# A change to a kernel

A Trainium2 kernel in Tile for eight cores. Each change is traced through the code before it is run; then its result is given, and at the end why.

## The inputs

From the reference program:

~~~python
D_MODEL = 1024
BATCH = 1
SEQ = 1024
DEPTH = 1
GRID_W = 64
CTX_LEN = 256
N_MOD = 6
D_MIX = D_MODEL
D_REC = D_MIX // 2
REC_HEADS = 8
REC_HEAD_DIM = D_REC // REC_HEADS
CONV_W = 4
LRU_C = 8.0
D_POOL = D_MIX // 4
POOL_WINDOWS = (2, 4, 8, 16)
POOL_GROUP = D_POOL // len(POOL_WINDOWS)
D_FOUR = D_MIX - D_REC - D_POOL
FOUR_HEADS = 4
FOUR_HEAD_DIM = D_FOUR // FOUR_HEADS
D_IN = 2 * D_REC + D_POOL + D_FOUR
N_GROUPS = 4
EXPERTS_PER_GROUP = 4
N_EXPERTS = N_GROUPS * EXPERTS_PER_GROUP
TOP_K_EXPERT = 2
D_EXPERT = 512
EPS = 1e-6
kernel_name = 'hybrid_rglru_pool_fourier_hmoe_dit'
~~~

The reference program's inputs, by name, type and shape, before any split over the cores:

~~~text
x: bfloat16 [1, 1024, 1024]
c: bfloat16 [1, 1024]
ctx: bfloat16 [1, 256, 1024]
c_ctx: bfloat16 [1024]
mod_w: bfloat16 [1, 1024, 6144]
mod_b: bfloat16 [1, 6144]
norm_mix_g: bfloat16 [1, 1024]
norm_ffn_g: bfloat16 [1, 1024]
w_in: bfloat16 [1, 1024, 1536]
conv_w: bfloat16 [1, 4, 512]
conv_b: bfloat16 [1, 512]
rec_gate_a_w: bfloat16 [1, 2, 8, 64, 64]
rec_gate_a_b: bfloat16 [1, 2, 512]
rec_gate_x_w: bfloat16 [1, 2, 8, 64, 64]
rec_gate_x_b: bfloat16 [1, 2, 512]
rec_lambda: bfloat16 [1, 2, 512]
pool_w: bfloat16 [1, 4, 64, 64]
pool_scale: bfloat16 [1, 256]
fourier_w: bfloat16 [1, 4, 64, 64]
w_out: bfloat16 [1, 1024, 1024]
router_group_w: bfloat16 [1, 1024, 4]
router_group_b: bfloat16 [1, 4]
router_expert_w: bfloat16 [1, 1024, 16]
router_expert_b: bfloat16 [1, 16]
expert_w_gate: bfloat16 [1, 16, 1024, 512]
expert_w_up: bfloat16 [1, 16, 1024, 512]
expert_w_down: bfloat16 [1, 16, 512, 1024]
final_norm_g: bfloat16 [1024]
~~~

## The kernel

This version passes the check below. Parts that the changes do not touch are left out, as marked.

~~~python
from contextlib import ExitStack
import numpy as np
import concourse.bass as bass
from concourse import mybir
ALL = ("core_a", "core_b", "hbm")
GRP = ("core_a", "core_b")
CAP = 64
def input_shard_spec():
    return {
        "x": (None, ALL, None),
        "ctx": (None, ALL, None),
        "c": (None, ALL),
        "c_ctx": (ALL,),
        "mod_w": (None, ALL, None),
        "conv_w": (None, None, ALL),
        "conv_b": (None, ALL),
        "rec_gate_a_w": (None, None, ALL, None, None),
        "rec_gate_a_b": (None, None, ALL),
        "rec_gate_x_w": (None, None, ALL, None, None),
        "rec_gate_x_b": (None, None, ALL),
        "rec_lambda": (None, None, ALL),
        "pool_w": (None, GRP, None, "hbm"),
        "pool_scale": (None, ALL),
        "fourier_w": (None, GRP, None, "hbm"),
        "expert_w_gate": (None, ALL, None, None),
        "expert_w_up": (None, ALL, None, None),
        "expert_w_down": (None, ALL, None, None),
    }
def _tables():
    p = np.arange(128)[:, None]
    k = np.arange(1024)[None, :]
    th = 2 * np.pi * ((k * p) % 1024) / 1024
    cosm = np.cos(th).reshape(128, 128, 8).transpose(0, 2, 1)
    sinm = np.sin(th).reshape(128, 128, 8).transpose(0, 2, 1)
    trig = np.stack([cosm, sinm], axis=1)
    thi = trig.astype(np.float16)
    trig = np.stack([thi, (trig - thi).astype(np.float16)], axis=1)
    d = np.arange(64)
    ph = 2 * np.pi * ((d[:, None] * d[None, :]) % 64) / 64
    dq = np.zeros((64, 8, 2, 64), np.float32)
    for q in range(8):
        ang = ph + 2 * np.pi * q / 8
        dq[:, q, 0] = np.cos(ang)
        dq[:, q, 1] = -np.sin(ang)
    bm = np.zeros((4, 1024, 1024), np.float32)
    ic = np.zeros((4, 1024), np.float32)
    for g, w in enumerate((2, 4, 8, 16)):
        def band(n):
            t = np.arange(n)
            lo = np.clip(t - w // 2, 0, n)
            hi = np.clip(t + (w - w // 2), 0, n)
            return ((t[:, None] >= lo[None, :]) & (t[:, None] < hi[None, :])).astype(np.float32), hi - lo
        rb, rc = band(16)
        cb, ccn = band(64)
        cnt = (rc[:, None] * ccn[None, :]).reshape(1024).astype(np.float32)
        bm[g] = np.einsum("ab,cd->acbd", rb, cb).reshape(1024, 1024) - np.diag(cnt)
        ic[g] = 1.0 / cnt
    return trig, dq, bm, ic
def kernel(tc, ins, outs):
    nc = tc.nc
    BF, F32, F16 = mybir.dt.bfloat16, mybir.dt.float32, mybir.dt.float16
    A, OP, AX = mybir.ActivationFunctionType, mybir.AluOpType, mybir.AxisListType
    G8 = [list(range(8))]
# ... lines 64 to 72 left out
    t_iota = nc.inline_tensor(
        np.tile(np.arange(CAP, dtype=np.float32), (128, 16)).astype(bfnp), name="t_iota")
    pid = nc.sync.partition_id()
    grp = pid // 2
    mm = nc.tensor.matmul
    V, S, P = nc.vector, nc.scalar, nc.gpsimd
    def act(out, in_, func=A.Copy, **kw):
        return S.activation(out=out, in_=in_, func=func, **kw)
    def exchange(out, in_, **kw):
        with tc.collective(replica_groups=G8, shared_outs=[out], sems=1) as cc:
            (r,) = cc.sems
            inc = cc.remote_dma_broadcast_einops(out, in_, remote_sem=r, **kw)
            cc.wait_inc(r, inc, acquire=[out])
        return cc
    def after(inst, *deps):
        for d in deps:
            if d is not None:
                tc.add_manual_dep(inst.ins, d.ins.name, mybir.DependencyInfo(
                    mybir.DependencyClass.Sync, mybir.DependencyReason.DATA), reason="order")
        return inst
    perm = tc.sbuf_pool(name="perm", bufs=1)
    psum = tc.psum_pool(name="ps", bufs=8)
    with perm as pp, psum as ps:
        def bank(shape=(128, 512), dt=F32, name="bk"):
            return ps.tile(list(shape), dt, name=name, tag="bk")
        idf = pp.tile([128, 128], F32, name="idf")
        idb = pp.tile([128, 128], BF, name="idb")
        onesf = pp.tile([128, 128], F32, name="onesf")
        onesb = pp.tile([128, 128], F16, name="onesb")
        mhalf = pp.tile([128, 16], F32, name="mhalf")
        vec = pp.tile([128, 128], F32, name="vec")
        wo = pp.tile([128, 8, 1024], BF, name="wo")
        wrf = pp.tile([128, 8, 20], F32, name="wrf")
        rbias = pp.tile([128, 20], F32, name="rbias")
        bcg = pp.tile([128, 1024], F32, name="bcg")
        bcr = pp.tile([128, 3, 1024], BF, name="bcr")
        bcv = [bcg[:], bcr[:, 0], bcr[:, 1], bcr[:, 2]]
        fgb = pp.tile([128, 1024], BF, name="fgb")
        xh = pp.tile([128, 1024], BF, name="xh")
        yrecv = pp.tile([128, 8, 2, 128], F16, name="yrecv")
        tri = pp.tile([128, 128], BF, name="tri")
        iota = pp.tile([128, 16, CAP], BF, name="iota")
        with tc.sbuf_pool(name="stA", bufs=1) as pa, ExitStack() as stack:
            mw = pp.tile([128, 6144], BF, name="mw", tag="t3")
            stg = pa.tile([64, 128], BF, name="stg")
            stb = pa.tile([32, 128], BF, name="stb")
            ch = pa.tile([32, 1024], BF, name="ch")
            cT = pa.tile([128, 2], BF, name="cT")
# ... lines 121 to 140 left out
            wi = pa.tile([128, 8, 128], BF, name="wi")
            wi2 = pa.tile([128, 8, 128], BF, name="wi2")
# ... lines 143 to 147 left out
            gab = pa.tile([128, 64], BF, name="gab")
            gxb = pa.tile([128, 64], BF, name="gxb")
            nc.sync.dma_start(out=gab[:], in_=ins["rec_gate_a_w"].rearrange("o d h i j -> (o d h i) j"))
            nc.sync.dma_start(out=gxb[:], in_=ins["rec_gate_x_w"].rearrange("o d h i j -> (o d h i) j"))
            pwf = pa.tile([128, 64], BF, name="pwf")
            nc.sync.dma_start(out=pwf[0:64, 0:32], in_=ins["fourier_w"][0, 0])
            nc.sync.dma_start(out=pwf[64:128, 0:32], in_=ins["pool_w"][0, 0])
            xTt = pp.tile([128, 2, 8, 4, 160], BF, name="xTt", tag="t1")
            xTa = [xTt[:, h] for h in range(2)]
            rcv1 = pa.tile([128, 8, 16, 2], F32, name="rcv1")
            rcv2 = pa.tile([128, 8, 32, 1], F32, name="rcv2")
            rbc = pa.tile([128, 8, 160], F32, name="rbc")
            cc = stack.enter_context(tc.collective(
                replica_groups=G8, shared_outs=[rcv1[:], xTt[:], rbc[:], rcv2[:], yrecv[:]], sems=6))
            slots = list(cc.sems)
            def xchg(out, in_, **kw):
                r = slots.pop(0)
                inc = cc.remote_dma_broadcast_einops(out, in_, remote_sem=r, **kw)
                trig = cc.last_trigger
                cc.wait_inc(r, inc, acquire=[out])
                return trig
            V.memset(onesf[:], 1.0)
            V.memset(onesb[:], 1.0)
            P.memset(mhalf[:], -0.5)
            c32 = pa.tile([128, 2], F32, name="c32")
            sc = pa.tile([128, 8], F32, name="sc")
# ... lines 174 to 176 left out
            cs = pa.tile([128, 2, 2], F16, name="cs")
            V.tensor_scalar(out=cs[:, :, 0], in0=sc[:, 2:4], scalar1=0.5, scalar2=None, op0=OP.mult)
            V.scalar_tensor_tensor(out=cs[:, :, 1], in0=sc[:, 2:4], scalar=0.5, in1=cs[:, :, 0], op0=OP.mult, op1=OP.subtract)
            def mod_part(rcv, ct0, nct, ncv, name):
                pm = bank((128, nct, ncv, 2), F32)
                for ct in range(nct):
                    mm(pm[:, ct], lhsT=mw[:, (ct0 + ct) * 128:(ct0 + ct + 1) * 128], rhs=cs[:, 0:ncv], start=True, stop=True)
                snd = pa.tile([128, nct, ncv], F32, name=name + "s", tag="snd")
                V.tensor_reduce(out=snd[:], in_=pm[:], axis=AX.X, op=OP.add)
                return xchg(rcv[:], snd[:], repeat="R p a c -> S p R a c")
            def mod_sum(rcv, ct0, nct, ncv, name):
                res = pa.tile([128, nct, ncv], F32, name=name)
                V.tensor_reduce(out=res[:], in_=rcv[:].rearrange("p r a c -> p a c r"), axis=AX.X, op=OP.add)
                V.tensor_tensor(out=res[:], in0=res[:],
                                in1=vec[:, ct0:ct0 + nct].unsqueeze(2).broadcast_to([128, nct, ncv]), op=OP.add)
                return res
            mod_part(rcv1, 0, 16, 2, "mod1")
            xl = [pa.tile([128, 4, 160], BF, name="xl%d" % h) for h in range(2)]
# ... lines 195 to 205 left out
            ss = pa.tile([128, 8], F32, name="ss")
            junk = pa.tile([128, 1024], BF, name="junk", tag="jk")
# ... lines 208 to 212 left out
            rdg = pa.tile([128, 160], F32, name="rdg", tag="rw")
# ... lines 214 to 218 left out
            rls = pa.tile([128, 160], F32, name="rls")
            V.tensor_copy(out=rls[:], in_=pr[:])
            trig_r = xchg(rbc[:], rls[:], repeat="R p f -> S p R f")
            chain = [trig_r, trig_r]
            def bulk(out, in_):
                d = after(nc.sync.dma_start(out=out, in_=in_), chain[-2])
                chain.append(d)
                return d
            bulk(mw[:, 2048:4096], ins["mod_w"][0, :, 2048:4096])
            bulk(mw[:, 4096:6144], ins["mod_w"][0, :, 4096:6144])
            dqt = pa.tile([64, 8, 2, 64], F32, name="dqt", tag="dq")
            bulk(dqt[:], t_dq[:, :])
            trg = pa.tile([128, 2, 2, 8, 128], F16, name="trg")
            bulk(trg[:, 0], t_trig[:, 0:2048])
            bulk(trg[:, 1], t_trig[:, 2048:4096])
            gli = pa.tile([128, 1024], F32, name="gli")
            gel, icb = gli[0:64, :], gli
            bulk(icb[64:96, :], t_ic[bass.ds(grp, 1), :].partition_broadcast(32))
            bmt = pa.tile([128, 8, 1024], BF, name="bmt", tag="t2")
# ... lines 238 to 242 left out
            wr = pa.tile([128, 8, 20], BF, name="wr")
            bulk(wr[:, :, 0:4], ins["router_group_w"][0].rearrange("(k p) e -> p k e", p=128))
            bulk(wr[:, :, 4:20], ins["router_expert_w"][0].rearrange("(k p) e -> p k e", p=128))
            rb = pa.tile([128, 20], BF, name="rb")
# ... lines 247 to 251 left out
            wu = pp.tile([128, 2, 8, 512], BF, name="wu")
            for e in range(2):
                for q in range(2):
                    bulk(wu[:, e, q * 4:q * 4 + 4], ins["expert_w_up"][0, e, q * 512:(q + 1) * 512].rearrange("(k p) h -> p k h", p=128))
            tp = bank((128, 64), BF)
            nc.tensor.transpose(tp[:], stg[:], idb[0:64, 0:64])
            V.tensor_copy(out=vec[:, 0:64], in_=tp[:])
# ... lines 259 to 262 left out
            sv = pa.tile([128, 16], F32, name="sv")
# ... lines 264 to 280 left out
            gs = pa.tile([128, 8, 2], F32, name="gs")
            V.scalar_tensor_tensor(out=gs[:], in0=mod1[:, 8:16], scalar=1.0,
                                   in1=vec[:, 48:56].unsqueeze(2).broadcast_to([128, 8, 2]), op0=OP.add, op1=OP.mult)
            whl = pa.tile([128, 2, 8, 128], F16, name="whl", tag="a1")
            whl2 = pa.tile([128, 2, 8, 128], F16, name="whl2", tag="a2")
            whc = pa.tile([128, 2, 8, 64], F16, name="whc", tag="a3")
# ... lines 287 to 291 left out
            sh = pa.tile([128, 8, 2, 2], F16, name="sh")
# ... lines 293 to 296 left out
            pz2 = [bank((128, 4, 128), F32) for _ in range(2)]
            def zmm(pz, mt, n, ks):
                for k in ks:
                    for h in range(2):
                        mm(pz[:], lhsT=(whl, whl2)[mt][:, h, k], rhs=xTa[k // 4][:, n * 4:n * 4 + 4, k % 4, 32:160],
                           start=(k == 0 and h == 0), stop=(k == 7 and h == 1))
            def zc(half):
                for k in range(half * 4, half * 4 + 4):
                    for h in range(2):
                        mm(pzc[:], lhsT=whc[:, h, k], rhs=xTa[half][:, :, k % 4, 0:32], start=(k == 0 and h == 0), stop=(k == 7 and h == 1))
# ... lines 307 to 314 left out
            zb = pa.tile([128, 2, 2], F32, name="zb")
            V.tensor_reduce(out=zb[:], in_=pb[:].rearrange("p m h c -> p m c h"), axis=AX.X, op=OP.add)
            mod_part(rcv2, 16, 32, 1, "mod2")
            wd = pp.tile([128, 2, 4, 1024], BF, name="wd", tag="t3")
# ... lines 319 to 321 left out
            pw32 = pa.tile([128, 32], F32, name="pw32")
            after(V.tensor_copy(out=pw32[:], in_=pwf[:, 0:32]), gs_i)
            Gr = pa.tile([128, 57, 64], F16, name="Gr")
            Gl = pa.tile([64, 57, 64], F16, name="Gl")
# ... lines 326 to 330 left out
            Gf = pa.tile([64, 32], F32, name="Gf")
# ... lines 332 to 339 left out
            wab = pa.tile([128, 2, 128], F32, name="wab")
# ... lines 341 to 344 left out
            nb = pa.tile([128, 2], F32, name="nb")
            zb2 = pa.tile([128, 2], F32, name="zb2")
# ... lines 347 to 349 left out
            zxc = pa.tile([64, 259], F32, name="zxc")
            zx = pa.tile([128, 515], F32, name="zx")
# ... lines 352 to 355 left out
            cb = pa.tile([128, 4], F32, name="cb")
# ... lines 357 to 360 left out
            u = pa.tile([128, 1280], F32, name="u")
            u2 = pa.tile([128, 512], F32, name="u2", tag="jk")
            def r4(ap):
                return ap.rearrange("p (r t) -> p r t", t=128)
            def conv(eng, dst, src, p0, n, bcol):
                np_ = slice(0, p0)
                eng.tensor_scalar(out=dst, in0=src[:, 0:n], scalar1=vec[np_, 66:67],
                                  scalar2=cb[np_, bcol:bcol + 1], op0=OP.mult, op1=OP.add)
                for t in range(1, 4):
                    eng.scalar_tensor_tensor(out=dst, in0=src[:, t:t + n], scalar=vec[np_, 66 + t:67 + t],
                                             in1=dst, op0=OP.mult, op1=OP.add)
# ... lines 372 to 383 left out
            zg = pa.tile([128, 1024], F32, name="zg")
# ... lines 385 to 387 left out
            CH = ((0, 256), (256, 512), (768, 512))
            thr = pa.tile([128, 1280], F32, name="thr", tag="a1")
            thx = pa.tile([128, 1280], F32, name="thx", tag="a2")
            av = pa.tile([128, 1280], F32, name="av", tag="a3")
# ... lines 392 to 404 left out
            zpf = pa.tile([128, 1024], F32, name="zpf")
# ... lines 406 to 414 left out
            ysend = pa.tile([128, 8, 2, 128], F16, name="ysend")
            yf32 = pa.tile([128, 1024], F32, name="yf32")
# ... lines 417 to 424 left out
            zst = pa.tile([128, 1024], F16, name="zst")
# ... lines 426 to 434 left out
            Tsb = pa.tile([128, 2, 8, 2, 32], F16, name="Tsb")
# ... lines 436 to 452 left out
            uw = pa.tile([128, 2, 8, 32], F16, name="uw")
# ... lines 454 to 466 left out
            gs2 = pa.tile([128, 8], F32, name="gs2")
            V.scalar_tensor_tensor(out=gs2[:], in0=mod2[:, 16:24, 0], scalar=1.0, in1=vec[:, 56:64], op0=OP.add, op1=OP.mult)
            m2h = pa.tile([128, 5, 8], F16, name="m2h")
            for vi, colv in enumerate((mod2[:, 0:8, 0], mod2[:, 8:16, 0], gs2[:], mod2[:, 24:32, 0])):
                P.tensor_copy(out=m2h[:, vi], in_=colv)
            P.tensor_tensor(out=m2h[:, 4], in0=mod2[:, 0:8, 0], in1=m2h[:, 0], op=OP.subtract)
            for vi in range(4):
                pv = [bank() for _ in range(2)]
                parts = (0, 4) if vi == 0 else (vi,)
                for k in range(8):
                    for pi, part in enumerate(parts):
                        mm(pv[k // 4][:, (k % 4) * 128:(k % 4 + 1) * 128], lhsT=m2h[:, part, k:k + 1].broadcast_to([128, 128]),
                           rhs=idb[:], start=(pi == 0), stop=(pi == len(parts) - 1))
                for n in range(2):
                    after(act(bcv[vi][:, n * 512:(n + 1) * 512], pv[n][:]), y_last)
            wr32 = pa.tile([128, 8, 20], F32, name="wr32", tag="rw")
            P.tensor_copy(out=wr32[:], in_=wr[:])
# ... lines 484 to 488 left out
            wg = pp.tile([128, 2, 8, 512], BF, name="wg", tag="t1")
            for e in range(2):
                for q in range(2):
                    bulk(wg[:, e, q * 4:q * 4 + 4], ins["expert_w_gate"][0, e, q * 512:(q + 1) * 512].rearrange("(k p) h -> p k h", p=128))
            for e in range(2):
                for q in range(2):
                    bulk(wd[:, e, q * 2:q * 2 + 2], ins["expert_w_down"][0, e, q * 256:(q + 1) * 256].rearrange("(k p) h -> p k h", p=128))
        with tc.sbuf_pool(name="stB", bufs=1) as pb_:
            x2 = pb_.tile([128, 1024], F32, name="x2")
            tmp = pb_.tile([128, 1024], F32, name="tmp")
            x2T = pb_.tile([128, 8, 128], F32, name="x2T")
            st_ = pb_.tile([128, 64], F32, name="st")
            junk2 = pb_.tile([128, 1024], F32, name="junk2")
            for n in range(2):
                sl = slice(n * 512, (n + 1) * 512)
                pm = bank()
                for r in range(8):
                    for h in range(2):
                        mm(pm[:], lhsT=yrecv[:, r, h], rhs=wo[:, r, sl], start=(r == 0 and h == 0), stop=(r == 7 and h == 1))
                V.tensor_tensor(out=tmp[:, sl], in0=pm[:], in1=bcv[0][:, sl], op=OP.mult)
                V.tensor_tensor(out=x2[:, sl], in0=tmp[:, sl], in1=xh[:, sl], op=OP.add)
                act(junk2[:, sl], x2[:, sl], A.Square, accum_out=st_[:, n:n + 1])
                pt = bank((128, 4, 128), F32)
                for k in range(4):
                    nc.tensor.transpose(pt[:, k], x2[:, n * 512 + k * 128:n * 512 + (k + 1) * 128], idf[:])
                act(x2T[:, n * 4:n * 4 + 4], pt[:])
            plg = bank((128, 20), F32)
            for k in range(8):
                mm(plg[:], lhsT=x2T[:, k], rhs=wrf[:, k], start=(k == 0), stop=(k == 7))
            V.tensor_tensor(out=st_[:, 2:3], in0=st_[:, 0:1], in1=st_[:, 1:2], op=OP.add)
            V.tensor_scalar(out=st_[:, 2:3], in0=st_[:, 2:3], scalar1=1.0 / 1024, scalar2=1e-6, op0=OP.mult, op1=OP.add)
            P.tensor_tensor(out=st_[:, 3:4], in0=st_[:, 2:3], in1=mhalf[:, 0:1], op=OP.pow)
            r2 = st_[:, 3:4]
            lg = pb_.tile([128, 20], F32, name="lg")
            V.scalar_tensor_tensor(out=lg[:], in0=plg[:], scalar=r2, in1=rbias[:], op0=OP.mult, op1=OP.add)
            hbf = pb_.tile([128, 1024], BF, name="hbf")
            V.scalar_tensor_tensor(out=junk2[:], in0=x2[:], scalar=r2, in1=bcv[2], op0=OP.mult, op1=OP.mult)
            V.tensor_tensor(out=hbf[:], in0=junk2[:], in1=bcv[1], op=OP.add)
            V.tensor_reduce(out=st_[:, 4:5], in_=lg[:, 0:4], axis=AX.X, op=OP.max)
            V.tensor_scalar(out=st_[:, 5:6], in0=st_[:, 4:5], scalar1=-1.0, scalar2=None, op0=OP.mult)
            eg = pb_.tile([128, 4], F32, name="eg")
            act(eg[:], lg[:, 0:4], A.Exp, bias=st_[:, 5:6], accum_out=st_[:, 6:7])
            V.reciprocal(out=st_[:, 7:8], in_=st_[:, 6:7])
            pen = pb_.tile([128, 4], F32, name="pen")
            V.tensor_scalar(out=pen[:], in0=lg[:, 0:4], scalar1=st_[:, 4:5], scalar2=None, op0=OP.is_lt)
            le = pb_.tile([128, 16], F32, name="le")
# ... lines 535 to 537 left out
            m8 = pb_.tile([128, 8], F32, name="m8")
            V.max(out=m8[:], in_=le[:])
            V.tensor_tensor(out=st_[:, 8:9], in0=m8[:, 0:1], in1=m8[:, 1:2], op=OP.subtract)
            act(st_[:, 9:10], st_[:, 8:9], A.Tanh, scale=0.5)
            V.tensor_scalar(out=st_[:, 10:11], in0=st_[:, 9:10], scalar1=st_[:, 7:8], scalar2=None, op0=OP.mult)
            V.scalar_tensor_tensor(out=st_[:, 11:12], in0=st_[:, 10:11], scalar=-1.0, in1=st_[:, 7:8], op0=OP.mult, op1=OP.add)
            V.tensor_scalar(out=st_[:, 12:13], in0=st_[:, 11:12], scalar1=0.5, scalar2=None, op0=OP.mult)
            sel = pb_.tile([128, 16], BF, name="sel")
            V.tensor_scalar(out=sel[:], in0=le[:], scalar1=m8[:, 1:2], scalar2=None, op0=OP.is_ge)
            gt1 = pb_.tile([128, 16], F32, name="gt1")
            gt2 = pb_.tile([128, 16], F32, name="gt2")
            V.tensor_scalar(out=gt1[:], in0=le[:], scalar1=m8[:, 0:1], scalar2=st_[:, 10:11], op0=OP.is_ge, op1=OP.mult)
            V.scalar_tensor_tensor(out=gt2[:], in0=sel[:], scalar=st_[:, 12:13], in1=gt1[:], op0=OP.mult, op1=OP.add)
            prk = bank((128, 16), F32)
            mm(prk[:], lhsT=tri[:], rhs=sel[:], start=True, stop=True)
            rk = pb_.tile([128, 16], BF, name="rk")
            msel = pb_.tile([128, 16], F32, name="msel")
            V.tensor_scalar(out=msel[:], in0=sel[:], scalar1=-1024.0, scalar2=1024.0, op0=OP.mult, op1=OP.add)
            V.tensor_tensor(out=rk[:], in0=prk[:], in1=msel[:], op=OP.add)
            Sm = pb_.tile([128, 16, CAP], BF, name="Sm")
            V.tensor_tensor(out=Sm[:], in0=iota[:], in1=rk[:].unsqueeze(2).broadcast_to([128, 16, CAP]), op=OP.is_equal)
            SG = pb_.tile([128, 2, 4, 8, 16], BF, name="SG")
            for j in range(2):
                P.tensor_tensor(out=SG[:, j].rearrange("p m r s -> p r m s"),
                                in0=Sm[:, j:16:2, :].rearrange("p r (m s) -> p r m s", s=16),
                                in1=gt2[:, j:16:2].unsqueeze(2).unsqueeze(3).broadcast_to([128, 8, 4, 16]), op=OP.mult)
            hdt = pb_.tile([128, 2, 8, 8, CAP], BF, name="hdt", tag="og")
            hd = [hdt[:, 0], hdt[:, 1]]
            hr = [pb_.tile([128, 8, 8, CAP], BF, name="hr%d" % j) for j in range(2)]
            for j in range(2):
                for d in range(8):
                    ph = bank((128, 8, CAP), F32)
                    mm(ph[:], lhsT=hbf[:, d * 128:(d + 1) * 128], rhs=Sm[:, j:16:2, :], start=True, stop=True)
                    if d % 2 == 0:
                        V.tensor_copy(out=hd[j][:, :, d], in_=ph[:])
                    else:
                        act(hd[j][:, :, d], ph[:])
                exchange(hr[j][:], hd[j], rearrange="R p S k f -> S p R k f")
            SGt = pb_.tile([128, 8, 128], BF, name="SGt")
            ptg = bank((128, 8, 128), BF)
            for j in range(2):
                for m in range(4):
                    nc.tensor.transpose(ptg[:, j * 4 + m], SG[:, j, m].rearrange("p r s -> p (r s)"), idb[:])
            V.tensor_copy(out=SGt[:], in_=ptg[:])
            yl = [pb_.tile([128, 4, 1024], BF, name="yl%d" % j) for j in range(2)]
            yb = [pb_.tile([128, 4, 1024], BF, name="yb%d" % j) for j in range(2)]
            for j in range(2):
                hid = pb_.tile([128, 4, 4, 8, 16], BF, name="hid", bufs=2)
                for t in range(4):
                    pgt = bank((128, 8, CAP), F32)
                    put = bank((128, 8, CAP), F32)
                    for w, dst in ((wg, pgt), (wu, put)):
                        for k in range(8):
                            mm(dst[:], lhsT=w[:, j, k, t * 128:(t + 1) * 128], rhs=hr[j][:, :, k], start=(k == 0), stop=(k == 7))
                    sg = pb_.tile([128, 8, CAP], F32, name="sg", bufs=2)
# ... lines 593 to 595 left out
                for m in range(4):
                    for n in range(2):
                        py = bank()
                        for t in range(4):
                            mm(py[:], lhsT=hid[:, t, m].rearrange("p r s -> p (r s)"), rhs=wd[:, j, t, n * 512:(n + 1) * 512], start=(t == 0), stop=(t == 3))
                        if n == 0:
                            V.tensor_copy(out=yl[j][:, m, 0:512], in_=py[:])
                        else:
                            act(yl[j][:, m, 512:1024], py[:])
                exchange(yb[j][:], yl[j][:], rearrange="R (S p) m f -> S (R p) m f")
            x3 = pb_.tile([128, 1024], F32, name="x3")
            ob = pb_.tile([128, 1024], BF, name="ob")
            for n in range(2):
                sl = slice(n * 512, (n + 1) * 512)
                pc = bank()
                for j in range(2):
                    for m in range(4):
                        mm(pc[:], lhsT=SGt[:, j * 4 + m], rhs=yb[j][:, m, sl], start=(j == 0 and m == 0), stop=(j == 1 and m == 3))
                V.tensor_tensor(out=tmp[:, sl], in0=pc[:], in1=bcv[3][:, sl], op=OP.mult)
                V.tensor_tensor(out=x3[:, sl], in0=tmp[:, sl], in1=x2[:, sl], op=OP.add)
                act(junk2[:, sl], x3[:, sl], A.Square, accum_out=st_[:, 20 + n:21 + n])
            V.tensor_tensor(out=st_[:, 22:23], in0=st_[:, 20:21], in1=st_[:, 21:22], op=OP.add)
            V.tensor_scalar(out=st_[:, 22:23], in0=st_[:, 22:23], scalar1=1.0 / 1024, scalar2=1e-6, op0=OP.mult, op1=OP.add)
            P.tensor_tensor(out=st_[:, 23:24], in0=st_[:, 22:23], in1=mhalf[:, 0:1], op=OP.pow)
            V.scalar_tensor_tensor(out=ob[:], in0=x3[:], scalar=st_[:, 23:24], in1=fgb[:], op0=OP.mult, op1=OP.mult)
            og = pb_.tile([128, 8, 1024], BF, name="og", tag="og")
            exchange(og[:], ob[:], repeat="R p f -> S p R f")
            nc.sync.dma_start(out=outs[0][0].rearrange("(r p) f -> p r f", p=128), in_=og[:])
~~~

## The check

Each version is built for the chip and then run in the instruction-level simulator with its race detector on. The run must end, and the outputs must be finite and agree with the reference within bounds. A version can fail by a data race, a semaphore race, a deadlock, NaN or inf, wrong values, a read of memory that it has not written, or a refusal by the build. The simulator fills memory that was never written with NaN and refuses most reads of bytes that still belong to an earlier tile. Tile gives a tile its slot at its first write; tiles of one tag take their slots in the order in which the code first writes them, while other ready work may be reordered; a deadlock over slots is found when the kernel is built.

## Change 1, to the kernel above

~~~diff
--- before.py
+++ after.py
@@ -22,9 +22,6 @@
         "pool_w": (None, GRP, None, "hbm"),
         "pool_scale": (None, ALL),
         "fourier_w": (None, GRP, None, "hbm"),
-        "expert_w_gate": (None, ALL, None, None),
-        "expert_w_up": (None, ALL, None, None),
-        "expert_w_down": (None, ALL, None, None),
     }
 def _tables():
     p = np.arange(128)[:, None]
@@ -58,7 +55,7 @@
     return trig, dq, bm, ic
 def kernel(tc, ins, outs):
     nc = tc.nc
-    BF, F32, F16 = mybir.dt.bfloat16, mybir.dt.float32, mybir.dt.float16
+    BF, F32, F16, I32 = mybir.dt.bfloat16, mybir.dt.float32, mybir.dt.float16, mybir.dt.int32
     A, OP, AX = mybir.ActivationFunctionType, mybir.AluOpType, mybir.AxisListType
     G8 = [list(range(8))]
     trig_np, dq_np, bm_np, ic_np = _tables()
@@ -104,12 +101,15 @@
         wo = pp.tile([128, 8, 1024], BF, name="wo")
         wrf = pp.tile([128, 8, 20], F32, name="wrf")
         rbias = pp.tile([128, 20], F32, name="rbias")
-        bcg = pp.tile([128, 1024], F32, name="bcg")
-        bcr = pp.tile([128, 3, 1024], BF, name="bcr")
-        bcv = [bcg[:], bcr[:, 0], bcr[:, 1], bcr[:, 2]]
+        bcg = pp.tile([128, 1024], BF, name="bcg")
+        bcr = pp.tile([128, 4, 1024], BF, name="bcr")
+        bcv = [bcg[:], bcr[:, 0], bcr[:, 1], bcr[:, 2], bcr[:, 3]]
         fgb = pp.tile([128, 1024], BF, name="fgb")
         xh = pp.tile([128, 1024], BF, name="xh")
         yrecv = pp.tile([128, 8, 2, 128], F16, name="yrecv")
+        xl = [pp.tile([128, 4, 160], BF, name="xl%d" % h) for h in range(2)]
+        xg = pp.tile([128, 1024], BF, name="xg")
+        g1c = pp.tile([128, 8], F32, name="g1c")
         tri = pp.tile([128, 128], BF, name="tri")
         iota = pp.tile([128, 16, CAP], BF, name="iota")
         with tc.sbuf_pool(name="stA", bufs=1) as pa, ExitStack() as stack:
@@ -191,7 +191,6 @@
                                 in1=vec[:, ct0:ct0 + nct].unsqueeze(2).broadcast_to([128, nct, ncv]), op=OP.add)
                 return res
             mod_part(rcv1, 0, 16, 2, "mod1")
-            xl = [pa.tile([128, 4, 160], BF, name="xl%d" % h) for h in range(2)]
             for h in range(2):
                 tpx = bank((128, 4, 160), BF)
                 for k in range(4):
@@ -252,7 +251,7 @@
             wu = pp.tile([128, 2, 8, 512], BF, name="wu")
             for e in range(2):
                 for q in range(2):
-                    bulk(wu[:, e, q * 4:q * 4 + 4], ins["expert_w_up"][0, e, q * 512:(q + 1) * 512].rearrange("(k p) h -> p k h", p=128))
+                    bulk(wu[:, e, q * 4:q * 4 + 4], ins["expert_w_up"][0, bass.ds(pid + 8 * e, 1), q * 512:(q + 1) * 512].rearrange("o (k p) h -> p (o k) h", p=128))
             tp = bank((128, 64), BF)
             nc.tensor.transpose(tp[:], stg[:], idb[0:64, 0:64])
             V.tensor_copy(out=vec[:, 0:64], in_=tp[:])
@@ -466,19 +465,19 @@
             mod2 = mod_sum(rcv2, 16, 32, 1, "mod2")
             gs2 = pa.tile([128, 8], F32, name="gs2")
             V.scalar_tensor_tensor(out=gs2[:], in0=mod2[:, 16:24, 0], scalar=1.0, in1=vec[:, 56:64], op0=OP.add, op1=OP.mult)
+            V.tensor_copy(out=g1c[:], in_=mod2[:, 0:8, 0])
             m2h = pa.tile([128, 5, 8], F16, name="m2h")
             for vi, colv in enumerate((mod2[:, 0:8, 0], mod2[:, 8:16, 0], gs2[:], mod2[:, 24:32, 0])):
                 P.tensor_copy(out=m2h[:, vi], in_=colv)
-            P.tensor_tensor(out=m2h[:, 4], in0=mod2[:, 0:8, 0], in1=m2h[:, 0], op=OP.subtract)
-            for vi in range(4):
+            P.tensor_tensor(out=m2h[:, 4], in0=mod2[:, 0:8, 0], in1=gs2[:], op=OP.mult)
+            for vi in (2, 4, 1, 0, 3):
                 pv = [bank() for _ in range(2)]
-                parts = (0, 4) if vi == 0 else (vi,)
                 for k in range(8):
-                    for pi, part in enumerate(parts):
-                        mm(pv[k // 4][:, (k % 4) * 128:(k % 4 + 1) * 128], lhsT=m2h[:, part, k:k + 1].broadcast_to([128, 128]),
-                           rhs=idb[:], start=(pi == 0), stop=(pi == len(parts) - 1))
+                    mm(pv[k // 4][:, (k % 4) * 128:(k % 4 + 1) * 128], lhsT=m2h[:, vi, k:k + 1].broadcast_to([128, 128]),
+                       rhs=idb[:], start=True, stop=True)
                 for n in range(2):
                     after(act(bcv[vi][:, n * 512:(n + 1) * 512], pv[n][:]), y_last)
+            P.tensor_tensor(out=xg[:], in0=xh[:], in1=bcv[2], op=OP.mult)
             wr32 = pa.tile([128, 8, 20], F32, name="wr32", tag="rw")
             P.tensor_copy(out=wr32[:], in_=wr[:])
             P.tensor_tensor(out=wrf[:], in0=wr32[:], in1=gs2[:].unsqueeze(2).broadcast_to([128, 8, 20]), op=OP.mult)
@@ -489,46 +488,50 @@
             wg = pp.tile([128, 2, 8, 512], BF, name="wg", tag="t1")
             for e in range(2):
                 for q in range(2):
-                    bulk(wg[:, e, q * 4:q * 4 + 4], ins["expert_w_gate"][0, e, q * 512:(q + 1) * 512].rearrange("(k p) h -> p k h", p=128))
+                    bulk(wg[:, e, q * 4:q * 4 + 4], ins["expert_w_gate"][0, bass.ds(pid + 8 * e, 1), q * 512:(q + 1) * 512].rearrange("o (k p) h -> p (o k) h", p=128))
             for e in range(2):
                 for q in range(2):
-                    bulk(wd[:, e, q * 2:q * 2 + 2], ins["expert_w_down"][0, e, q * 256:(q + 1) * 256].rearrange("(k p) h -> p k h", p=128))
+                    bulk(wd[:, e, q * 2:q * 2 + 2], ins["expert_w_down"][0, bass.ds(pid + 8 * e, 1), q * 256:(q + 1) * 256].rearrange("o (k p) h -> p (o k) h", p=128))
         with tc.sbuf_pool(name="stB", bufs=1) as pb_:
-            x2 = pb_.tile([128, 1024], F32, name="x2")
-            tmp = pb_.tile([128, 1024], F32, name="tmp")
+            hr = [pb_.tile([128, 8, 8, CAP], BF, name="hr%d" % j) for j in range(2)]
+            yb = [pb_.tile([128, 4, 1024], BF, name="yb%d" % j) for j in range(2)]
+            crv = pb_.tile([128, 8, 4], F32, name="crv")
             x2T = pb_.tile([128, 8, 128], F32, name="x2T")
-            st_ = pb_.tile([128, 64], F32, name="st")
-            junk2 = pb_.tile([128, 1024], F32, name="junk2")
+            sqT = pb_.tile([128, 8, 128], F32, name="sqT")
+            st_ = pb_.tile([128, 32], F32, name="st")
+            plg = bank((128, 20), F32)
+            pss = bank((128, 1), F32)
+            for n in range(2):
+                pm = bank((128, 4, 128), F32)
+                for k in range(4):
+                    d = n * 4 + k
+                    for r in range(8):
+                        for h in range(2):
+                            mm(pm[:, k], lhsT=wo[:, r, d * 128:(d + 1) * 128], rhs=yrecv[:, r, h], start=(r == 0 and h == 0), stop=(r == 7 and h == 1))
+                    V.scalar_tensor_tensor(out=x2T[:, d], in0=pm[:, k], scalar=g1c[:, d:d + 1], in1=xl[n][:, k, 32:160], op0=OP.mult, op1=OP.add)
+                    act(sqT[:, d], x2T[:, d], A.Square)
+            for d in range(8):
+                mm(pss[:], lhsT=sqT[:, d], rhs=onesf[:, 0:1], start=(d == 0), stop=(d == 7))
+            for d in range(8):
+                mm(plg[:], lhsT=x2T[:, d], rhs=wrf[:, d], start=(d == 0), stop=(d == 7))
+            V.tensor_scalar(out=st_[:, 2:3], in0=pss[:], scalar1=1.0 / 1024, scalar2=1e-6, op0=OP.mult, op1=OP.add)
+            P.tensor_tensor(out=st_[:, 3:4], in0=st_[:, 2:3], in1=mhalf[:, 0:1], op=OP.pow)
+            r2 = st_[:, 3:4]
+            mixs = pb_.tile([128, 1024], F32, name="mixs")
+            hbf = pb_.tile([128, 1024], BF, name="hbf")
+            th = pb_.tile([128, 1024], F32, name="th")
             for n in range(2):
                 sl = slice(n * 512, (n + 1) * 512)
                 pm = bank()
                 for r in range(8):
-                    for h in range(2):
-                        mm(pm[:], lhsT=yrecv[:, r, h], rhs=wo[:, r, sl], start=(r == 0 and h == 0), stop=(r == 7 and h == 1))
-                V.tensor_tensor(out=tmp[:, sl], in0=pm[:], in1=bcv[0][:, sl], op=OP.mult)
-                V.tensor_tensor(out=x2[:, sl], in0=tmp[:, sl], in1=xh[:, sl], op=OP.add)
-                act(junk2[:, sl], x2[:, sl], A.Square, accum_out=st_[:, n:n + 1])
-                pt = bank((128, 4, 128), F32)
-                for k in range(4):
-                    nc.tensor.transpose(pt[:, k], x2[:, n * 512 + k * 128:n * 512 + (k + 1) * 128], idf[:])
-                act(x2T[:, n * 4:n * 4 + 4], pt[:])
-            plg = bank((128, 20), F32)
-            for k in range(8):
-                mm(plg[:], lhsT=x2T[:, k], rhs=wrf[:, k], start=(k == 0), stop=(k == 7))
-            V.tensor_tensor(out=st_[:, 2:3], in0=st_[:, 0:1], in1=st_[:, 1:2], op=OP.add)
-            V.tensor_scalar(out=st_[:, 2:3], in0=st_[:, 2:3], scalar1=1.0 / 1024, scalar2=1e-6, op0=OP.mult, op1=OP.add)
-            P.tensor_tensor(out=st_[:, 3:4], in0=st_[:, 2:3], in1=mhalf[:, 0:1], op=OP.pow)
-            r2 = st_[:, 3:4]
+                    mm(pm[:], lhsT=yrecv[:, r, 0], rhs=wo[:, r, sl], start=(r == 0), stop=(r == 7))
+                act(mixs[:, sl], pm[:])
+                V.tensor_tensor(out=th[:, sl], in0=pm[:], in1=bcv[4][:, sl], op=OP.mult)
+                V.tensor_tensor(out=th[:, sl], in0=th[:, sl], in1=xg[:, sl], op=OP.add)
+                V.scalar_tensor_tensor(out=hbf[:, sl], in0=th[:, sl], scalar=r2, in1=bcv[1][:, sl], op0=OP.mult, op1=OP.add)
             lg = pb_.tile([128, 20], F32, name="lg")
             V.scalar_tensor_tensor(out=lg[:], in0=plg[:], scalar=r2, in1=rbias[:], op0=OP.mult, op1=OP.add)
-            hbf = pb_.tile([128, 1024], BF, name="hbf")
-            V.scalar_tensor_tensor(out=junk2[:], in0=x2[:], scalar=r2, in1=bcv[2], op0=OP.mult, op1=OP.mult)
-            V.tensor_tensor(out=hbf[:], in0=junk2[:], in1=bcv[1], op=OP.add)
             V.tensor_reduce(out=st_[:, 4:5], in_=lg[:, 0:4], axis=AX.X, op=OP.max)
-            V.tensor_scalar(out=st_[:, 5:6], in0=st_[:, 4:5], scalar1=-1.0, scalar2=None, op0=OP.mult)
-            eg = pb_.tile([128, 4], F32, name="eg")
-            act(eg[:], lg[:, 0:4], A.Exp, bias=st_[:, 5:6], accum_out=st_[:, 6:7])
-            V.reciprocal(out=st_[:, 7:8], in_=st_[:, 6:7])
             pen = pb_.tile([128, 4], F32, name="pen")
             V.tensor_scalar(out=pen[:], in0=lg[:, 0:4], scalar1=st_[:, 4:5], scalar2=None, op0=OP.is_lt)
             le = pb_.tile([128, 16], F32, name="le")
@@ -537,58 +540,100 @@
                                    in1=lg[:, 4:20].rearrange("p (g e) -> p g e", g=4), op0=OP.mult, op1=OP.add)
             m8 = pb_.tile([128, 8], F32, name="m8")
             V.max(out=m8[:], in_=le[:])
-            V.tensor_tensor(out=st_[:, 8:9], in0=m8[:, 0:1], in1=m8[:, 1:2], op=OP.subtract)
-            act(st_[:, 9:10], st_[:, 8:9], A.Tanh, scale=0.5)
-            V.tensor_scalar(out=st_[:, 10:11], in0=st_[:, 9:10], scalar1=st_[:, 7:8], scalar2=None, op0=OP.mult)
-            V.scalar_tensor_tensor(out=st_[:, 11:12], in0=st_[:, 10:11], scalar=-1.0, in1=st_[:, 7:8], op0=OP.mult, op1=OP.add)
-            V.tensor_scalar(out=st_[:, 12:13], in0=st_[:, 11:12], scalar1=0.5, scalar2=None, op0=OP.mult)
             sel = pb_.tile([128, 16], BF, name="sel")
             V.tensor_scalar(out=sel[:], in0=le[:], scalar1=m8[:, 1:2], scalar2=None, op0=OP.is_ge)
-            gt1 = pb_.tile([128, 16], F32, name="gt1")
-            gt2 = pb_.tile([128, 16], F32, name="gt2")
-            V.tensor_scalar(out=gt1[:], in0=le[:], scalar1=m8[:, 0:1], scalar2=st_[:, 10:11], op0=OP.is_ge, op1=OP.mult)
-            V.scalar_tensor_tensor(out=gt2[:], in0=sel[:], scalar=st_[:, 12:13], in1=gt1[:], op0=OP.mult, op1=OP.add)
-            prk = bank((128, 16), F32)
-            mm(prk[:], lhsT=tri[:], rhs=sel[:], start=True, stop=True)
+            prk = bank((128, 2, 16), F32)
+            mm(prk[:, 0], lhsT=tri[:], rhs=sel[:], start=True, stop=True)
+            mm(prk[:, 1], lhsT=onesb[:], rhs=sel[:], start=True, stop=True)
             rk = pb_.tile([128, 16], BF, name="rk")
             msel = pb_.tile([128, 16], F32, name="msel")
             V.tensor_scalar(out=msel[:], in0=sel[:], scalar1=-1024.0, scalar2=1024.0, op0=OP.mult, op1=OP.add)
-            V.tensor_tensor(out=rk[:], in0=prk[:], in1=msel[:], op=OP.add)
+            V.tensor_tensor(out=rk[:], in0=prk[:, 0], in1=msel[:], op=OP.add)
             Sm = pb_.tile([128, 16, CAP], BF, name="Sm")
-            V.tensor_tensor(out=Sm[:], in0=iota[:], in1=rk[:].unsqueeze(2).broadcast_to([128, 16, CAP]), op=OP.is_equal)
             SG = pb_.tile([128, 2, 4, 8, 16], BF, name="SG")
+            SGt = pb_.tile([128, 8, 128], BF, name="SGt")
+            gt2 = pb_.tile([128, 16], F32, name="gt2")
+            def onehot(j):
+                V.tensor_tensor(out=Sm[:, j * 8:j * 8 + 8], in0=iota[:, j * 8:j * 8 + 8],
+                                in1=rk[:, j * 8:j * 8 + 8].unsqueeze(2).broadcast_to([128, 8, CAP]), op=OP.is_equal)
             for j in range(2):
-                P.tensor_tensor(out=SG[:, j].rearrange("p m r s -> p r m s"),
-                                in0=Sm[:, j:16:2, :].rearrange("p r (m s) -> p r m s", s=16),
-                                in1=gt2[:, j:16:2].unsqueeze(2).unsqueeze(3).broadcast_to([128, 8, 4, 16]), op=OP.mult)
-            hdt = pb_.tile([128, 2, 8, 8, CAP], BF, name="hdt", tag="og")
-            hd = [hdt[:, 0], hdt[:, 1]]
-            hr = [pb_.tile([128, 8, 8, CAP], BF, name="hr%d" % j) for j in range(2)]
-            for j in range(2):
+                onehot(j)
+            cpk = pb_.tile([128, 8, 4], F32, name="cpk")
+            P.memset(cpk[:], 0.0)
+            V.tensor_copy(out=cpk[:, :, 0:2], in_=prk[:, 1].rearrange("p (j s) -> p s j", j=2))
+            V.tensor_reduce(out=st_[:, 5:6], in_=prk[:, 1], axis=AX.X, op=OP.max)
+            V.tensor_copy(out=cpk[:, :, 2:3], in_=st_[:, 5:6].unsqueeze(1).broadcast_to([128, 8, 1]))
+            V.tensor_scalar(out=st_[:, 6:7], in0=st_[:, 4:5], scalar1=-1.0, scalar2=None, op0=OP.mult)
+            eg = pb_.tile([128, 4], F32, name="eg")
+            act(eg[:], lg[:, 0:4], A.Exp, bias=st_[:, 6:7], accum_out=st_[:, 7:8])
+            V.reciprocal(out=st_[:, 8:9], in_=st_[:, 7:8])
+            V.tensor_tensor(out=st_[:, 9:10], in0=m8[:, 0:1], in1=m8[:, 1:2], op=OP.subtract)
+            act(st_[:, 10:11], st_[:, 9:10], A.Tanh, scale=0.5)
+            V.tensor_scalar(out=st_[:, 11:12], in0=st_[:, 10:11], scalar1=st_[:, 8:9], scalar2=None, op0=OP.mult)
+            V.scalar_tensor_tensor(out=st_[:, 12:13], in0=st_[:, 11:12], scalar=-1.0, in1=st_[:, 8:9], op0=OP.mult, op1=OP.add)
+            V.tensor_scalar(out=st_[:, 13:14], in0=st_[:, 12:13], scalar1=0.5, scalar2=None, op0=OP.mult)
+            gt1 = pb_.tile([128, 16], F32, name="gt1")
+            V.tensor_scalar(out=gt1[:], in0=le[:], scalar1=m8[:, 0:1], scalar2=st_[:, 11:12], op0=OP.is_ge, op1=OP.mult)
+            V.scalar_tensor_tensor(out=gt2[:], in0=sel[:], scalar=st_[:, 13:14], in1=gt1[:], op0=OP.mult, op1=OP.add)
+            hdt = pb_.tile([128, 2, 8, 8, CAP], BF, name="hdt")
+            yl = [pb_.tile([128, 4, 1024], BF, name="yl%d" % j) for j in range(2)]
+            x2 = pb_.tile([128, 1024], F32, name="x2")
+            x3 = pb_.tile([128, 1024], F32, name="x3")
+            ci = pb_.tile([1, 16], I32, name="ci")
+            PE = mybir.EngineType.PE
+            def dispatch(j):
                 for d in range(8):
                     ph = bank((128, 8, CAP), F32)
-                    mm(ph[:], lhsT=hbf[:, d * 128:(d + 1) * 128], rhs=Sm[:, j:16:2, :], start=True, stop=True)
+                    mm(ph[:], lhsT=hbf[:, d * 128:(d + 1) * 128], rhs=Sm[:, j * 8:j * 8 + 8], start=True, stop=True)
                     if d % 2 == 0:
-                        V.tensor_copy(out=hd[j][:, :, d], in_=ph[:])
+                        V.tensor_copy(out=hdt[:, j, :, d], in_=ph[:])
                     else:
-                        act(hd[j][:, :, d], ph[:])
-                exchange(hr[j][:], hd[j], rearrange="R p S k f -> S p R k f")
-            SGt = pb_.tile([128, 8, 128], BF, name="SGt")
-            ptg = bank((128, 8, 128), BF)
-            for j in range(2):
-                for m in range(4):
-                    nc.tensor.transpose(ptg[:, j * 4 + m], SG[:, j, m].rearrange("p r s -> p (r s)"), idb[:])
-            V.tensor_copy(out=SGt[:], in_=ptg[:])
-            yl = [pb_.tile([128, 4, 1024], BF, name="yl%d" % j) for j in range(2)]
-            yb = [pb_.tile([128, 4, 1024], BF, name="yb%d" % j) for j in range(2)]
-            for j in range(2):
+                        act(hdt[:, j, :, d], ph[:])
+            def weights_t():
+                for j in range(2):
+                    P.tensor_tensor(out=SG[:, j].rearrange("p m r s -> p r m s"),
+                                    in0=Sm[:, j * 8:j * 8 + 8, :].rearrange("p r (m s) -> p r m s", s=16),
+                                    in1=gt2[:, j * 8:j * 8 + 8].unsqueeze(2).unsqueeze(3).broadcast_to([128, 8, 4, 16]), op=OP.mult)
+                ptg = bank((128, 8, 128), BF)
+                for j in range(2):
+                    for m in range(4):
+                        nc.tensor.transpose(ptg[:, j * 4 + m], SG[:, j, m].rearrange("p r s -> p (r s)"), idb[:])
+                act(SGt[:], ptg[:])
+            def sized():
+                cr = pb_.tile([1, 4], F32, name="cr")
+                V.tensor_reduce(out=cr[:], in_=crv[0:1].rearrange("p r c -> p c r"), axis=AX.X, op=OP.max)
+                cw = pb_.tile([1, 16], F32, name="cw")
+                V.memset(cw[:], 0.0)
+                V.tensor_scalar(out=cw[:, 0:2], in0=cr[:, 0:2], scalar1=1.0, scalar2=float(CAP), op0=OP.max, op1=OP.min)
+                for m in range(1, 4):
+                    V.tensor_scalar(out=cw[:, 2 * m:2 * m + 2], in0=cr[:, 0:2], scalar1=float(16 * m), scalar2=511.0, op0=OP.is_gt, op1=OP.mult)
+                V.tensor_scalar(out=cw[:, 2:8], in0=cw[:, 2:8], scalar1=1.0, scalar2=None, op0=OP.add)
+                V.tensor_copy(out=cw[:, 8:9], in_=cr[:, 2:3])
+                V.tensor_copy(out=ci[:], in_=cw[:])
+                out = []
+                for j in range(2):
+                    n = nc.values_load(ci[0:1, j:j + 1], engines=[PE], min_val=1, max_val=CAP)
+                    ra, rb_ = nc.tensor.shape_register(8 * j), nc.tensor.shape_register(8 * j + 1)
+                    i0 = nc.tensor.move_shape([ra, rb_], [[(1, n), (8 * CAP, 8), (1, 1), (1, 1)], [(1, n), (CAP, 8), (1, 1), (1, 1)]])
+                    ws = [nc.values_load(ci[0:1, 2 * m + j:2 * m + j + 1], engines=[PE], min_val=1, max_val=512) for m in range(1, 4)]
+                    rw = [nc.tensor.shape_register(8 * j + 2 + m) for m in range(3)]
+                    i1 = nc.tensor.move_shape(rw, [[(1, w), (1, 1), (1, 1), (1, 1)] for w in ws])
+                    out.append((ra, rb_, rw, i0, i1))
+                return out
+            def expert(j, regs):
                 hid = pb_.tile([128, 4, 4, 8, 16], BF, name="hid", bufs=2)
                 for t in range(4):
                     pgt = bank((128, 8, CAP), F32)
                     put = bank((128, 8, CAP), F32)
                     for w, dst in ((wg, pgt), (wu, put)):
                         for k in range(8):
-                            mm(dst[:], lhsT=w[:, j, k, t * 128:(t + 1) * 128], rhs=hr[j][:, :, k], start=(k == 0), stop=(k == 7))
+                            o_, r_ = dst[:], hr[j][:, :, k]
+                            if regs is not None and k > 0:
+                                i = mm(o_.shape_from_register(regs[1]), lhsT=w[:, j, k, t * 128:(t + 1) * 128],
+                                       rhs=r_.shape_from_register(regs[0]), start=False, stop=(k == 7))
+                                after(i, regs[3])
+                            else:
+                                mm(o_, lhsT=w[:, j, k, t * 128:(t + 1) * 128], rhs=r_, start=(k == 0), stop=(k == 7))
                     sg = pb_.tile([128, 8, CAP], F32, name="sg", bufs=2)
                     act(sg[:], pgt[:], A.Silu)
                     V.tensor_tensor(out=hid[:, t].rearrange("p m r s -> p r m s"), in0=sg[:].rearrange("p r (m s) -> p r m s", s=16),
@@ -597,27 +642,69 @@
                     for n in range(2):
                         py = bank()
                         for t in range(4):
-                            mm(py[:], lhsT=hid[:, t, m].rearrange("p r s -> p (r s)"), rhs=wd[:, j, t, n * 512:(n + 1) * 512], start=(t == 0), stop=(t == 3))
+                            o_, r_ = py[:], wd[:, j, t, n * 512:(n + 1) * 512]
+                            if regs is not None and m > 0 and t > 0:
+                                i = mm(o_.shape_from_register(regs[2][m - 1]), lhsT=hid[:, t, m].rearrange("p r s -> p (r s)"),
+                                       rhs=r_.shape_from_register(regs[2][m - 1]), start=False, stop=(t == 3))
+                                after(i, regs[4])
+                            else:
+                                mm(o_, lhsT=hid[:, t, m].rearrange("p r s -> p (r s)"), rhs=r_, start=(t == 0), stop=(t == 3))
                         if n == 0:
                             V.tensor_copy(out=yl[j][:, m, 0:512], in_=py[:])
                         else:
                             act(yl[j][:, m, 512:1024], py[:])
-                exchange(yb[j][:], yl[j][:], rearrange="R (S p) m f -> S (R p) m f")
-            x3 = pb_.tile([128, 1024], F32, name="x3")
+            def combine(prev):
+                for n in range(2):
+                    sl = slice(n * 512, (n + 1) * 512)
+                    pc = bank()
+                    for j in range(2):
+                        for m in range(4):
+                            mm(pc[:], lhsT=SGt[:, j * 4 + m], rhs=yb[j][:, m, sl], start=(j == 0 and m == 0), stop=(j == 1 and m == 3))
+                    V.tensor_tensor(out=th[:, sl], in0=pc[:], in1=bcv[3][:, sl], op=OP.mult)
+                    V.tensor_tensor(out=x3[:, sl], in0=th[:, sl], in1=prev[:, sl], op=OP.add)
             ob = pb_.tile([128, 1024], BF, name="ob")
-            for n in range(2):
-                sl = slice(n * 512, (n + 1) * 512)
-                pc = bank()
+            og = wo
+            def finish():
+                for n in range(2):
+                    sl = slice(n * 512, (n + 1) * 512)
+                    act(mixs[:, sl], x3[:, sl], A.Square, accum_out=st_[:, 20 + n:21 + n])
+                V.tensor_tensor(out=st_[:, 22:23], in0=st_[:, 20:21], in1=st_[:, 21:22], op=OP.add)
+                V.tensor_scalar(out=st_[:, 22:23], in0=st_[:, 22:23], scalar1=1.0 / 1024, scalar2=1e-6, op0=OP.mult, op1=OP.add)
+                P.tensor_tensor(out=st_[:, 23:24], in0=st_[:, 22:23], in1=mhalf[:, 0:1], op=OP.pow)
+                V.scalar_tensor_tensor(out=ob[:], in0=x3[:], scalar=st_[:, 23:24], in1=fgb[:], op0=OP.mult, op1=OP.mult)
+                exchange(og[:], ob[:], repeat="R p f -> S p R f")
+                nc.sync.dma_start(out=outs[0][0].rearrange("(r p) f -> p r f", p=128), in_=og[:])
+            with tc.collective(replica_groups=G8, shared_outs=[crv[:], hr[0][:], hr[1][:], yb[0][:], yb[1][:]], sems=5) as cb_:
+                sm = list(cb_.sems)
+                def xb(out, in_, pat):
+                    r = sm.pop(0)
+                    inc = cb_.remote_dma_broadcast_einops(out, in_, remote_sem=r, rearrange=pat)
+                    cb_.wait_inc(r, inc, acquire=[out])
+                xb(crv[:], cpk[:], "R p S f -> S p R f")
                 for j in range(2):
-                    for m in range(4):
-                        mm(pc[:], lhsT=SGt[:, j * 4 + m], rhs=yb[j][:, m, sl], start=(j == 0 and m == 0), stop=(j == 1 and m == 3))
-                V.tensor_tensor(out=tmp[:, sl], in0=pc[:], in1=bcv[3][:, sl], op=OP.mult)
-                V.tensor_tensor(out=x3[:, sl], in0=tmp[:, sl], in1=x2[:, sl], op=OP.add)
-                act(junk2[:, sl], x3[:, sl], A.Square, accum_out=st_[:, 20 + n:21 + n])
-            V.tensor_tensor(out=st_[:, 22:23], in0=st_[:, 20:21], in1=st_[:, 21:22], op=OP.add)
-            V.tensor_scalar(out=st_[:, 22:23], in0=st_[:, 22:23], scalar1=1.0 / 1024, scalar2=1e-6, op0=OP.mult, op1=OP.add)
-            P.tensor_tensor(out=st_[:, 23:24], in0=st_[:, 22:23], in1=mhalf[:, 0:1], op=OP.pow)
-            V.scalar_tensor_tensor(out=ob[:], in0=x3[:], scalar=st_[:, 23:24], in1=fgb[:], op0=OP.mult, op1=OP.mult)
-            og = pb_.tile([128, 8, 1024], BF, name="og", tag="og")
-            exchange(og[:], ob[:], repeat="R p f -> S p R f")
-            nc.sync.dma_start(out=outs[0][0].rearrange("(r p) f -> p r f", p=128), in_=og[:])
+                    dispatch(j)
+                    xb(hr[j][:], hdt[:, j], "R p S k f -> S p R k f")
+                weights_t()
+                regs = sized()
+                for n in range(2):
+                    sl = slice(n * 512, (n + 1) * 512)
+                    P.tensor_tensor(out=x2[:, sl], in0=mixs[:, sl], in1=bcv[0][:, sl], op=OP.mult)
+                    P.tensor_tensor(out=x2[:, sl], in0=x2[:, sl], in1=xh[:, sl], op=OP.add)
+                for j in range(2):
+                    expert(j, regs[j])
+                    xb(yb[j][:], yl[j][:], "R (S p) m f -> S (R p) m f")
+            combine(x2)
+            finish()
+            over = nc.values_load(ci[0:1, 8:9], min_val=0, max_val=128)
+            with tc.If(over > CAP):
+                V.tensor_scalar(out=rk[:], in0=rk[:], scalar1=float(-CAP), scalar2=None, op0=OP.add)
+                for j in range(2):
+                    onehot(j)
+                    dispatch(j)
+                    exchange(hr[j][:], hdt[:, j], rearrange="R p S k f -> S p R k f")
+                weights_t()
+                for j in range(2):
+                    expert(j, None)
+                    exchange(yb[j][:], yl[j][:], rearrange="R (S p) m f -> S (R p) m f")
+                combine(x3)
+                finish()
~~~

### Trace

1. Hunks in order.
   - Shard spec: three expert entries removed.
   - `I32` added.
   - `bcg` becomes BF, `bcr` gets a fourth row, `bcv` has five entries; `xl`, `xg`, `g1c` join `pp`.
   - `xl` leaves `pa`.
   - `wu`, `wg`, `wd` loads use `bass.ds(pid + 8 * e, 1)`.
   - `m2h[:, 4]` becomes gate times `gs2`; loop order is (2, 4, 1, 0, 3).
   - stB: mixer output is computed transposed for the router and plain for `hbf`; counts in `prk[:, 1]`, `cpk`, `crv`; PE shape registers; one five-semaphore collective; `og = wo`; an overflow pass under `tc.If`.

2. Expert placement. Does each core load the experts whose tokens reach it? Core `pid` loads `pid` (e=0) and `pid + 8` (e=1). Dispatch uses `Sm[:, j * 8:j * 8 + 8]`, whose column r is expert 8j+r, sent to S=r. Core 3 receives experts 3 and 11 and loaded 3 and 11. `"o (k p) h -> p (o k) h"` gives [128,4,512] for q=0 and q=1; for `wd`, 256 rows give [128,2,1024]. `pid` is a sync value and `bulk` issues on sync. Inputs absent from the spec, such as `router_group_w`, are indexed whole. Placement agrees.

3. Broadcast vectors. For vi=4 the target is `bcr[:, 3]`, source `m2h[:, 4]`, written by the P multiply before the loop. `xg` reads `xh` and `bcv[2]`, filled at the first trip, vi=2. Each 128-column slice is one closed matmul, so clearing the bank's bits for the next slice loses no sum. `g1c` is copied from `mod2`, just built by `mod_sum`.

4. Transposed mixer. `lhsT=wo[:, r, d*128:...]`, `rhs=yrecv[:, r, h]` gives [feature, token]. `g1c[:, d:d+1]` is per feature and `xl[n][:, k, 32:160]` is feature 4n+k: d=0 is n=0,k=0; d=5 is n=1,k=1; d=7 is n=1,k=3. Is `xl` raw x? Lines 195 to 205, which write it, are left out; the RMS factor is exchanged separately through `rbc`, which fits raw x. VectorE reads `pm[:, 0]` while PE would write `pm[:, 1]` in one bank. The Trainium skill's PSUM page calls that a collision; the two share one tile, and Tile serialises same-bank pairs within a tensor. No conflict.

5. Router and `hbf`. `pss` sums `sqT` over features against `onesf[:, 0:1]`, giving [128 tokens, 1]; `plg` uses fp32 `x2T` with both halves of `yrecv`. `hbf` = (mix·g1·gs2 + x·gs2)·r2 + shift, algebraically the old expression. It takes only the fp16 high half, whose error is below BF rounding. Routing itself keeps both halves. Values hold.

6. Counts. `prk` has two closed groups in one bank: the second `start` clears bits only, not `prk[:, 0]`'s data. F16 `onesb` with BF `sel` is the same mix as `yrecv` with `wo`. `"p (j s) -> p s j"` puts expert 8j+s at `cpk[:, s, j]`, and column 2 carries the sender's largest count to all eight. `crv[0:1]` reduced over r gives this core's two maxima and a global maximum equal on all cores. `P.memset` covers column 3, so no byte sent is unwritten.

7. Register shapes. Suppose count 20 for j=0: `cw[0]`=20; m=1 gives 511+1=512 at index 2; m=2 and 3 give 1 at indices 4 and 6. The loads use `2 * m + j`, the same indices. `hr[j][:, :, k]` has row step 8·64=512, matching `(8 * CAP, 8)`; `dst` has step 64, matching `(CAP, 8)`. Is the PSUM beyond n unwritten? No: k=0 runs full size with `start=True`, so bits are set and data written everywhere; k=1..7 add only columns below n. Columns past n are zero because no one-hot reaches them, and so are their `hid` rows; m=2 with t≥1 at width 1 loses only zeros. At count 64, all are full. Clamping gives 1..64, in the declared range.

8. Register reuse. j=0 uses 0..4, j=1 uses 8..12; each is written once, and `after(i, regs[3])` or `after(i, regs[4])` orders each use behind its move. The number of PE shape registers is not shown; the Trainium skill does not say.

9. Collective. Five `xb` calls pop five semaphores: `crv`, `hr0`, `hr1`, `yb0`, `yb1`; each semaphore has one increment and one wait. All five destinations are in `shared_outs`. Local readers of each follow its `wait_inc(..., acquire=[out])`. `yl[j]`, `hdt[:, j]` and `cpk` are sources written before their sends. No semaphore is shared.

10. `og = wo`. Could a peer's output land in `wo` before local matmuls finish? `exchange` names `og[:]` as shared out, so a core's readiness follows its own accesses to `wo`; moreover, `ob` on every peer depends on this core's `yb` data, sent after its `hbf` used `wo`. Closed twice. The second `finish` writes `wo` after the first output DMA's read, a tracked dependency.

11. Overflow. `over` is identical on all cores, so all enter or none do. Ranks 64..127 become 0..63, exact in BF; unselected ones stay near 960 or above and never match. `combine(x3)` adds onto the previous sum elementwise. A slot holds 128 tokens at most, so one extra pass suffices.

12. Space in bytes. `pp`: small tiles 2112 (idf to vec), wo 16384, wrf and rbias 736, bcg 2048, bcr 8192, fgb and xh 4096, yrecv 4096, xl 2560, xg 2048, g1c 32, tri 256, iota 2048, t3 16384, t1 20480, wu 16384: 97856. stB: hr and yb 32768, x2T and sqT 8192, mixs and th 8192, hbf 2048, Sm, SG and SGt 6144, hdt and yl 32768, x2 and x3 8192, hid 8192, sg 4096, ob 2048, the small ones about 1060: 113700. Together about 211556 against about 208 KiB (224 less 16 KiB). It fits by about 1.2 KiB on printed tiles.

13. PSUM tags. In the transposed mixer, `pm` tiles precede `pss` and `plg` in write order; at most a few of eight are live. `ptg` is 2048 bytes. Experts use `pgt`, `put`, `py`, freed by ACT or VectorE reads. No cycle shows. P operands (`mixs`, `xh`, `Sm`, `gt2`) are all SBUF.

14. Weighing. No certain fault was met. The closest margins are SBUF space and the register or conditional-collective machinery. The riskiest new access is the shortened PSUM accumulation; the full-width `start=(k == 0)` matmul closes it. A pass is forecast, with a build refusal over space next in likelihood.

Verdict before the run: it passes the check (chance of passing: 69 in 100).

### Result

The version passed the check.

## Why change 1 passed

A near version deadlocked:

~~~text
concourse.bass_interp.DeadlockException: Deadlock detected!
Tile og_1597 (needed by I-1598, InstRemoteDMABroadcastHostgenTriggerAnt from kernel.py::79) is waiting for a slot of tag 'og' (without tag= or offset=, a tile's tag is its name) of pool 'stB' (bufs=1); all of that tag's slots are held by hdt_1105.
If the tiles on a line above must be live at the same time, raise bufs= for their tag or give some of them another tag.
Core 0, ins I-1600, InstRemoteDMABroadcastHostgenTriggerAnt from kernel.py::81 deadlocked waiting for instruction I-1598, InstRemoteDMABroadcastHostgenTriggerAnt from kernel.py::79 to complete in instruction I-1600
[cut]
~~~

From that version to this one:

~~~diff
--- before.py
+++ after.py
@@ -576,5 +576,5 @@
             V.tensor_scalar(out=gt1[:], in0=le[:], scalar1=m8[:, 0:1], scalar2=st_[:, 11:12], op0=OP.is_ge, op1=OP.mult)
             V.scalar_tensor_tensor(out=gt2[:], in0=sel[:], scalar=st_[:, 13:14], in1=gt1[:], op0=OP.mult, op1=OP.add)
-            hdt = pb_.tile([128, 2, 8, 8, CAP], BF, name="hdt", tag="og")
+            hdt = pb_.tile([128, 2, 8, 8, CAP], BF, name="hdt")
             yl = [pb_.tile([128, 4, 1024], BF, name="yl%d" % j) for j in range(2)]
             x2 = pb_.tile([128, 1024], F32, name="x2")
@@ -644,7 +644,7 @@
                         for t in range(4):
                             o_, r_ = py[:], wd[:, j, t, n * 512:(n + 1) * 512]
-                            if regs is not None and m > 0:
+                            if regs is not None and m > 0 and t > 0:
                                 i = mm(o_.shape_from_register(regs[2][m - 1]), lhsT=hid[:, t, m].rearrange("p r s -> p (r s)"),
-                                       rhs=r_.shape_from_register(regs[2][m - 1]), start=(t == 0), stop=(t == 3))
+                                       rhs=r_.shape_from_register(regs[2][m - 1]), start=False, stop=(t == 3))
                                 after(i, regs[4])
                             else:
@@ -664,4 +664,5 @@
                     V.tensor_tensor(out=x3[:, sl], in0=th[:, sl], in1=prev[:, sl], op=OP.add)
             ob = pb_.tile([128, 1024], BF, name="ob")
+            og = wo
             def finish():
                 for n in range(2):
@@ -672,5 +673,4 @@
                 P.tensor_tensor(out=st_[:, 23:24], in0=st_[:, 22:23], in1=mhalf[:, 0:1], op=OP.pow)
                 V.scalar_tensor_tensor(out=ob[:], in0=x3[:], scalar=st_[:, 23:24], in1=fgb[:], op0=OP.mult, op1=OP.mult)
-                og = pb_.tile([128, 8, 1024], BF, name="og", tag="og")
                 exchange(og[:], ob[:], repeat="R p f -> S p R f")
                 nc.sync.dma_start(out=outs[0][0].rearrange("(r p) f -> p r f", p=128), in_=og[:])
~~~

The riskiest place is the life of `hdt`. `dispatch(j)` fills it before the exchanges to `hr[j]`, and the arm under `tc.If(over > CAP)` calls `dispatch(j)` and sends `hdt[:, j]` again, after the first `finish()`. So `hdt` must keep its slot past the first output exchange.

The near version gave `hdt` and the `og` tile of `finish()` one tag, `tag="og"`, in `stB` with `bufs=1`. Its message says `og_1597`, needed by I-1598, waits for the slot that `hdt_1105` holds. That `og` is the one of the first `finish()`: tiles of one tag are first written in code order, so the second `og` would find the slot held by the first `og`, not by `hdt`. The release of `hdt` follows its accesses in the arm, and the arm comes after that `finish()`: a cycle. The rule, one slot per `bufs` for a tag and a release after all accessors, comes from the message and Tile's rules.

In the starting kernel the same shared tag was safe, because nothing touched `hdt` after `og` was written.

Here `hdt = pb_.tile([128, 2, 8, 8, CAP], BF, name="hdt")` has a slot of its own, and `og = wo` asks for none. `wo` has `og`'s shape, [128, 8, 1024] in BF. Its last readers before the output are the mixer matmuls, and each core's `ob` needs every core's `yl`, computed after them. The diff's remaining change, `t > 0`, concerns PSUM widths and no slot.

On a chip. No chip run of this version is shown, and a pass in the simulator leaves that open.

The trace in hindsight. The forecast was right, and step 10 closed half of the decisive risk: whether `wo` may receive the output. The other half, `hdt` kept live by the arm, is in no step. Step 1 does not list the lost `tag="og"`, and step 13, with "No cycle shows", tested only PSUM tags.

Step 9 is false in "each semaphore has one increment and one wait": eight senders each raise a receiver's semaphore, and `wait_inc` here executes nothing; later accesses to the acquired buffer wait.

Recounted with tiles padded to 32 bytes, step 12's 97856 holds for printed tiles, and 113700 and 211556 are 4 bytes over, from its "about 1060" for 1056. Its "stA grows by 2080 net" is true only of `pp` and `stA` together: `pp` grows by 4640 and `stA` itself loses the 2560 of `xl`. Step 4 rested partly on left-out lines, and step 8 left the number of shape registers open. The pass shows that the checker accepts both, and the space. Whether the run entered the arm is not shown.

To carry over. When a change adds a later conditional pass that reuses a tile, check every tile sharing its tag: with `bufs=1`, one first written between the two uses can never get the slot if the later pass must come after it.
